# A change to a kernel

A Trainium2 kernel in raw Bass. Each change is traced through the code before it is run; then its result is given, and at the end why.

## The inputs

From the reference program:

~~~python
D_MODEL = 1024
BATCH = 1
SEQ = 256
DEPTH = 1
HG_HEADS = 4
HG_DK = 128
HG_DV = 128
HG_W = HG_HEADS * HG_DV
HG_CHUNK = 64
HG_F_MIN = 1e-6
DA_HEADS = 4
DA_DQK = 64
DA_DV = 2 * DA_DQK
DA_W = DA_HEADS * DA_DV
DA_QBLOCK = 128
MASK_VALUE = -1e30
RW_HEADS = 8
RW_DH = 64
RW_W = RW_HEADS * RW_DH
RW_LORA_W = 64
RW_LORA_A = 64
RW_LORA_G = 128
RW_IN_SIZES = (RW_W, RW_W, RW_W, RW_LORA_W, RW_LORA_A, RW_LORA_G)
RW_IN_W = 1792
RW_GN_EPS = 64e-5
IN_SIZES = (HG_HEADS * HG_DK, HG_HEADS * HG_DK, HG_W, HG_W,
            DA_HEADS * 2 * DA_DQK, DA_HEADS * 2 * DA_DQK, DA_W, RW_IN_W)
IN_W = 5376
N_BRANCH = 3
MIX_W = HG_W + DA_W + RW_W
N_EXPERTS = 16
N_GROUPS = 4
EXPERTS_PER_GROUP = 4
TOP_K = 2
D_EXPERT = 512
ALPHA = (2.0 * DEPTH) ** 0.25
BETA = (8.0 * DEPTH) ** -0.25
LN_EPS = 1e-5
RMS_EPS = 1e-6
kernel_name = "hybrid_hgrn2_diffattn_rwkv7_groupmoe_deepnorm"
_drawn_inputs = setup_inputs
def setup_inputs(seed: int = 0) -> dict:
    key = jax.random.key(seed)
    ks = iter(jax.random.split(key, 40))
    L, D = DEPTH, D_MODEL
    def nrm(shape, std):
        return std * jax.random.normal(next(ks), shape, jnp.float32)
    return {
        "x": nrm((BATCH, SEQ, D), 1.0),
        "c": nrm((BATCH, D), 1.0),
        "w_ada": nrm((L, D, 6 * D), 0.5 * D ** -0.5),
        "b_ada": nrm((L, 6 * D), 0.02),
        "w_in": nrm((L, D, IN_W), D ** -0.5),
        "hg_lb_logits": nrm((L, HG_HEADS * HG_DK), 1.0),
        "hg_norm_g": 1.0 + nrm((L, HG_DV), 0.02),
        "da_lambda": nrm((L, 4, DA_DQK), 0.1),
        "da_subln_g": 1.0 + nrm((L, DA_DV), 0.02),
        "rw_mu": jax.random.uniform(next(ks), (L, RW_IN_W), jnp.float32),
        "rw_w0": -1.0 + nrm((L, RW_W), 0.5),
        "rw_w_up": nrm((L, RW_LORA_W, RW_W), 0.1),
        "rw_a0": nrm((L, RW_W), 0.1),
        "rw_a_up": nrm((L, RW_LORA_A, RW_W), RW_LORA_A ** -0.5),
        "rw_g_up": nrm((L, RW_LORA_G, RW_W), RW_LORA_G ** -0.5),
        "rw_k_k": 0.85 + nrm((L, RW_W), 0.02),
        "rw_k_a": 1.0 + nrm((L, RW_W), 0.02),
        "rw_r_k": nrm((L, RW_HEADS, RW_DH), 0.1),
        "rw_gn_g": 1.0 + nrm((L, RW_W), 0.02),
        "rw_gn_b": nrm((L, RW_W), 0.02),
        "w_merge": nrm((L, N_BRANCH, D, D), D ** -0.5),
        "b_merge": nrm((L, N_BRANCH, D), 0.02),
        "w_branch": nrm((L, MIX_W, D), BETA * HG_W ** -0.5),
        "w_out": nrm((L, D, D), BETA * D ** -0.5),
        "ln_g": 1.0 + nrm((L, 2, D), 0.02),
        "ln_b": nrm((L, 2, D), 0.02),
        "w_router": nrm((D, N_EXPERTS), D ** -0.5),
        "router_bias": nrm((N_EXPERTS,), 0.01),
        "w_exp_gate": nrm((L, N_EXPERTS, D, D_EXPERT), D ** -0.5),
        "w_exp_up": nrm((L, N_EXPERTS, D, D_EXPERT), D ** -0.5),
        "w_exp_down": nrm((L, N_EXPERTS, D_EXPERT, D), BETA * D_EXPERT ** -0.5),
    }
def setup_inputs(seed=0):
    import zlib
    import numpy as np
    out = dict(_drawn_inputs(seed))
    spreads = {}
    factors = {'hg_norm_g': 3.818,
     'da_lambda': 2.688,
     'da_subln_g': 3.991,
     'rw_k_k': 8.0,
     'rw_k_a': 3.735,
     'rw_gn_g': 8.0,
     'rw_gn_b': 8.0,
     'b_merge': 4.056}
    for name, (base, spread) in spreads.items():
        noise = np.random.default_rng([zlib.crc32(name.encode()), seed]).standard_normal(out[name].shape)
        drawn = base * np.exp(spread * noise) if base else spread * noise
        out[name] = __import__('jax').numpy.asarray(drawn.astype(out[name].dtype))
    for name, factor in factors.items():
        out[name] = (out[name] * factor).astype(out[name].dtype)
    return out
~~~

## The kernel

This version passes the check below. Parts that the changes do not touch are left out, as marked.

~~~python
import concourse.bass as bass
from concourse import mybir
from contextlib import ExitStack
import math
F32 = mybir.dt.float32
I32 = mybir.dt.int32
ALU = mybir.AluOpType
ACT = mybir.ActivationFunctionType
AX = mybir.AxisListType
P = 128
T = 256
D = 1024
KT = D // P
# ... lines 14 to 17 left out
E = 16
FE = 512
CAP = 64
PASSES = T // CAP
PAIRS = E // 2
# ... lines 23 to 63 left out
    def wait_read(self, eng, name):
        t, full, free, k = self.at(name)
        eng.wait_ge(free, k + 1)
def build(nc, xt, w_ada, w_in, w_merge, w_branch, w_out, w_router, w_gate, w_up, w_down,
          vecs, consts, lam_row, rbias_row, rw_w_up, rw_a_up, rw_g_up, out):
    ctx = ExitStack()
    with ctx:
        def sem(name):
            return ctx.enter_context(nc.semaphore(name))
# ... lines 73 to 75 left out
        bank = [ctx.enter_context(nc.psum_tensor(f"bank{i}", [P, 512], F32)) for i in range(8)]
# ... lines 77 to 82 left out
        def tiles(ap, n):
            return ap.rearrange("p (n t) -> p n t", n=n)
# ... lines 85 to 92 left out
        xT = take(2048)
        ring.append(A[:, place[0]:place[0] + UNIT])
        uT = take(2048)
# ... lines 96 to 112 left out
        u2_s, u2_b, res_s, res_b = [smx[:, 8 * i:8 * i + 8] for i in range(4)]
# ... lines 114 to 121 left out
        def M(name):
            i = MATS.index(name)
            return cst[:, i * P:(i + 1) * P]
        def V(name, i=0, n=1):
            return vec[:, VEC_AT[name][0] + i:VEC_AT[name][0] + i + n]
        def over(m, n):
            return m.unsqueeze(1).to_broadcast([P, n, m.shape[-1]])
        LN_EXP, SIGMOID = "natural_log_exp_and_others", "sigmoid_and_others"
        proj_names = (["ada0", "adaT0"] + [f"rw{i}" for i in (6, 2, 3, 0, 1)] + ["hgf0", "hgf1", "hgq0", "hgq1", "rw4", "rw5"]
# ... lines 131 to 134 left out
                      + [f"u2t{i}" for i in range(4)] + ["rank"])
        PJ = Groups(nc, ctx, "proj", bank[0:2], proj_names)
        lev_names = [f"a{b}_{i}" for b in (64, 32, 16, 8, 4, 0) for i in range(2)]
        lev_names.insert(2, "a128")
        HD = Groups(nc, ctx, "mix", bank[6:8], lev_names + ["hgo0", "hgo1", "hgs0", "hgs1"]
# ... lines 140 to 164 left out
        RW = Groups(nc, ctx, "rwkv", bank[2:6], rw_names)
# ... lines 166 to 206 left out
        s_ready, nmax_ready, e_ready, p_ready = sem("scores_ready"), sem("negmax_ready"), sem("exp_ready"), sem("probs_ready")
        lam_ready, lam_exp = sem("lambda_sums_ready"), sem("lambda_exp_ready")
        m_ready, xt_ready, nl_ready = sem("rw_matrices_ready"), sem("rw_inverse_started"), sem("rw_level_mask_ready")
        pool_ch, dq_ready, head_ready = sem("pool_chain"), sem("attention_q_ready"), sem("head_factors_ready")
        st_ready = sem("rw_state_ready")
        go_sq, go_ln, go_d = sem("gn_squared"), sem("gn_rstd"), sem("gn_centred")
# ... lines 213 to 219 stand in the diff
        dve_ch, act_ch = sem("dve_chain"), sem("act_chain")
# ... lines 221 to 227 stand in the diff
        sig_ready, h_ready = sem("silu_ready"), sem("hidden_ready")
        hT_full, hT_ready = sem("hidden_transposed"), sem("hidden_t_ready")
        y_full, y_ready = sem("down_done"), sem("y_ready")
        comb_full, comb_added = sem("combine_done"), sem("combine_added")
# ... lines 232 to 237 stand in the diff
        HT_ = rwx_a[:, 2048:2560]
        SG = rwx_a[:, 2560:3072]
        place[0] = work0
        U2K = take(2048)
        PK = take(2048)
        PWT = take(2048)
        Y = take(1024)
        PW = gates[2]
# ... lines 246 to 257 left out
        RB = route[:, 0:E]
        rt2 = route[:, 16:20]
        scores, chosen = route[:, 20:52], route[:, 52:84]
        slot = route[:, 196:228]
# ... lines 262 to 277 left out
        def _(sp):
# ... lines 279 to 309 left out
            sp.dma_start(tiles(xT, KT), xt).then_inc(x_in, 16)
# ... lines 311 to 316 left out
            sp.dma_start(lam_sb, lam_row.to_broadcast([P, 256])).then_inc(row_in, 16)
            sp.dma_start(wr.rearrange("p (k e) -> p k e", k=KT), w_router).then_inc(row_in, 16)
            sp.dma_start(route[:, 0:E], rbias_row.to_broadcast([P, E])).then_inc(row_in, 16)
            for i in range(5, len(units)):
                load(i)
            def expert_load(s, what, e):
                w, kt = ((w_gate, KT), (w_up, KT), (w_down, FE // P))[what]
                src = w[bass.ds(e, 1), :, :, :].rearrange("e p k c -> p (e k) c")
                sp.dma_start(ring[s].rearrange("p (k c) -> p k c", k=kt), src).then_inc(slot_in[s], 16)
            def load_gates(p, odd, n):
                sp.wait_ge(gate_full, n - 1)
                for j in range(2):
                    expert_load(gate_slots[odd][j], 0, 2 * p + j)
# ... lines 330 to 341 left out
            def last_pairs(n):
                load_gates(PAIRS - 1, 1, n + 1)
                load_pair(PAIRS - 2, n)
                load_pair(PAIRS - 1, n + 1)
# ... lines 346 to 354 left out
            t, full, free, k = PJ.at("u2t3")
# ... lines 356 to 361 left out
            with sp.Fori(1, PAIRS // 2 - 1) as h:
                two_pairs(2 * h, 2 * h)
            last_pairs(PAIRS - 2)
            over_ = sp.value_load(flag_i[0:1, 0:1], min_val=0, max_val=1)
            with sp.If(over_ > 0):
                with sp.Fori(1, PASSES) as b:
                    load_gates(0, 0, b * PAIRS)
                    with sp.Fori(0, PAIRS // 2 - 1) as h:
                        two_pairs(2 * h, b * PAIRS + 2 * h)
                    last_pairs(b * PAIRS + PAIRS - 2)
            for i in range(4):
                sp.wait_ge(x2_ready, 2 * i + 2)
                sp.dma_start(out[:, 2 * i:2 * i + 2, :], tiles(uT, KT)[:, 2 * i:2 * i + 2, :]).then_inc(out_done, 16)
            sp.wait_ge(out_done, 64)
        @block.gpsimd
        def _(pool):
            n = [0]
            def link(ins):
                n[0] += 1
                ins.then_inc(pool_ch, 1)
# ... lines 382 to 384 left out
            def one_head(dst, src, head, *more):
                return nc.gpsimd.tensor_scalar(dst, src, M("pair")[:, head * 64:head * 64 + 1], *more)
            pool.wait_ge(u_ready, KT)
            nc.gpsimd.tensor_scalar(xT, xT, ALPHA, None, ALU.mult).then_inc(x_scaled, 1)
# ... lines 389 to 392 left out
            for m in range(4):
                ins = nc.gpsimd.tensor_scalar(vs3[:, m, :], vs3[:, m, :], V("mu", 8 + m), None, ALU.mult)
                ins.then_inc(pool_ch, 1)
# ... lines 396 to 403 left out
            for hf in range(2):
# ... lines 405 to 415 left out
                for i, b in enumerate(LEVELS[1:6]):
                    if i >= 2:
                        RW.wait_full(pool, f"{hf}y{LEVELS[i - 1]}_1")
                    nc.gpsimd.tensor_tensor(tiles(NL[i % 2], 8), tiles(NT, 8), over(M(f"lev{b}"), 8),
                                            ALU.mult).then_inc(nl_ready, 1)
# ... lines 421 to 441 stand in the diff
            def mod_rows(r, q):
                G = HD if r else PJ
                if q == 0:
                    G.claim(pe, f"ada{r}")
                t, full, free, n = G.at(f"ada{r}")
# ... lines 447 to 457 left out
            def mod_cols(r):
                pe.wait_ge(modrow_ready, r + 1)
                t, full = (HD if r else PJ).claim(pe, f"adaT{r}")
                for i in range(4):
                    last = nc.tensor.transpose(t[:, i * P:(i + 1) * P], modrow[:, i * P:(i + 1) * P], M("ident"))
                last.then_inc(full, 1)
            uv = tiles(uT, KT)
# ... lines 465 to 506 left out
            def head_sums(what):
                for i in range(2):
                    t, full = RW.claim(pe, f"{what}{i}")
                    mm(t[:, :], M("pair"), kk_sq[:, i * 512:(i + 1) * 512], start=True, stop=True).then_inc(full, 1)
# ... lines 511 to 557 left out
            for s in range(2):
                pe.wait_ge(osq_ready, s + 1)
                t, full = HD.claim(pe, f"hgs{s}")
                mm(t[:, :], M("ones_dv"), lvE[:, s * 512:(s + 1) * 512], start=True, stop=True).then_inc(full, 1)
# ... lines 562 to 577 left out
                    last = nc.tensor.transpose(t[:, h * P:(h + 1) * P], S8[:, 2 * h, i * P:(i + 1) * P], M("ident"))
# ... lines 579 to 602 left out
                            last = nc.tensor.transpose(t[:, o:o + P], src[:, 2 * hf + jj, s * P:(s + 1) * P], M("ident"))
# ... lines 604 to 607 left out
            for s in range(2):
                pe.wait_ge(osq_ready, 2 + s + 1)
                t, full = HD.claim(pe, f"das{s}")
                mm(t[:, :], M("ones_dv"), daSq[:, s * 512:(s + 1) * 512], start=True, stop=True).then_inc(full, 1)
            def gn_mean(hf):
                pe.wait_ge(orw_copied, hf + 1)
                t, full = RW.claim(pe, f"{hf}gm")
                mm(t[:, :], M("pair_mean"), o_rw[:, hf * 512:(hf + 1) * 512], start=True, stop=True).then_inc(full, 1)
            def gn_var(hf):
                pe.wait_ge(go_sq, hf + 1)
                t, full = RW.claim(pe, f"{hf}gv")
                mm(t[:, :], M("pair_mean"), kk_gn(hf), start=True, stop=True).then_inc(full, 1)
# ... lines 620 to 647 left out
                        last = nc.tensor.transpose(t[:, i * P:(i + 1) * P], XT[:, q:q + P], M("ident"))
# ... lines 649 to 680 left out
                                last = nc.tensor.transpose(t[:, n * P:(n + 1) * P], XT[:, q:q + P], M("ident"))
# ... lines 682 to 770 left out
            def norm_sum(t, full, src, quarter_ready, n0):
                for k in range(KT):
                    if k % 2 == 0:
                        pe.wait_ge(quarter_ready, n0 + k // 2 + 1)
                    last = mm(t[:, 0:T], M("ones_d"), tiles(src, KT)[:, k, :], start=(k == 0), stop=(k == KT - 1))
                last.then_inc(full, 1)
            norm_sum(*PJ.claim(pe, "ln1m"), xT, y1_ready, 0)
            norm_sum(*PJ.claim(pe, "ln1v"), LNT, lnsq, 0)
# ... lines 779 to 785 stand in the diff
            t, full = PJ.claim(pe, "logitT")
            for s in range(2):
                last = nc.tensor.transpose(t[:, s * E:(s + 1) * E], lgT[0:E, s * P:(s + 1) * P], M("ident")[0:E, 0:E])
            last.then_inc(full, 1)
            for i in range(4):
                t, full = PJ.claim(pe, f"u2t{i}")
                for j in range(4):
                    m = (i % 2) * 4 + j
                    last = nc.tensor.transpose(t[:, j * P:(j + 1) * P], uv[:, m, (i // 2) * P:(i // 2 + 1) * P], M("ident"))
                last.then_inc(full, 1)
            pe.wait_ge(chosen_ready, 1)
            t, full = PJ.claim(pe, "rank")
            ch = chosen.rearrange("p (b e) -> p b e", b=2)
            mm(t[:, 0:E], M("before"), ch[:, 0, :], start=True, stop=True)
            mm(t[:, E:2 * E], M("before"), ch[:, 1, :], start=True, stop=False)
            mm(t[:, E:2 * E], M("ones"), ch[:, 0, :], start=False, stop=True)
# ... lines 802 to 830 stand in the diff
                        pe.wait_ge(slot_in[s], 16 * (n if what else h) + 16 * (front_uses[s] + 1))
                    for k in range(KT):
                        for j in range(2):
                            w = ring[slots[j]].rearrange("p (k c) -> p k c", k=KT)
                            last = mm(bank[bk][j * 64:j * 64 + 64, :], xg3[:, k, j * 64:j * 64 + 64], w[:, k, :],
# ... lines 836 to 846 stand in the diff
                for half in range(2):
                    for k in range(4):
                        for j in range(2):
                            w = ring[4 + j].rearrange("p (k c) -> p k c", k=4)
# ... lines 851 to 874 stand in the diff
            with pe.If(over_ > 0):
                with pe.Fori(1, PASSES) as b:
                    one_pass(b, b * PAIRS, b * (PAIRS // 2))
            norm_sum(bank[0], ln2_sum, xT, y1_ready, 4)
            norm_sum(bank[1], ln2_sum, LNT, lnsq, 4)
        @block.scalar
        def _(act):
            n = [0]
            def link(ins):
                n[0] += 1
                ins.then_inc(act_ch, 1)
                act.wait_ge(act_ch, n[0])
            def done(ins, s, v):
                ins.then_inc(s, 1)
                act.wait_ge(s, v)
            def fn(out_, in_, f, **kw):
                return nc.scalar.activation(out_, in_, f, **kw)
            act.wait_ge(vec_in, 16)
            done(fn(condc, V("c", 0, 8), ACT.Sigmoid), cond_sig, 1)
# ... lines 894 to 896 left out
            def shift_in(*groups):
                for g in groups:
                    t, free, k = PJ.wait_full(act, f"rw{g}")
                    done(fn(rwx[:, 2 * g:2 * g + 2, 1:], tiles(t[:, :], 2), ACT.Copy), free, k)
            def copy_in(name, g, dst):
                t, free, k = PJ.wait_full(act, f"{name}{g}")
                done(fn(dst[:, g * 512:(g + 1) * 512], t[:, :], ACT.Copy), free, k)
# ... lines 904 to 908 left out
            for what, dst, v in (("lw", sig_w, "w0"), ("la", a_rw, "a0")):
                for i in range(2):
                    t, free, k = RW.wait_full(act, f"{what}{i}")
                    for j in range(2):
                        m = 2 * i + j
                        ins = fn(dst[:, m * T:(m + 1) * T], t[:, j * T:(j + 1) * T], ACT.Sigmoid, bias=V(v, m))
                        if j:
                            done(ins, free, k)
                        else:
                            link(ins)
            act.nop().then_inc(lora_done, 1)
            for i in range(2):
                t, free, k = RW.wait_full(act, f"lg{i}")
                done(fn(g_rw[:, i * 512:(i + 1) * 512], t[:, :], ACT.Copy), free, k)
# ... lines 923 to 925 left out
            for g in range(2):
                t, free, k = PJ.wait_full(act, f"hgf{g}")
                link(fn(hb0[:, g * 512:(g + 1) * 512], t[:, :], ACT.Sigmoid))
                done(fn(hk[:, g * 512:(g + 1) * 512], t[:, :], ACT.Sigmoid, scale=-1.0), free, k)
# ... lines 930 to 933 left out
            link(fn(g_inv, cs0, ACT.Exp, scale=DECAY))
            link(fn(cs0, cs0, ACT.Exp, scale=-DECAY))
            done(fn(sig_w, sig_w, ACT.Exp, scale=-DECAY), dec_ready, 1)
# ... lines 937 to 941 left out
            done(fn(kk_sq, kk_sq, ACT.Exp, scale=-0.5), kk_n, 2)
# ... lines 943 to 946 left out
            link(fn(lvE, lvE, ACT.Exp, scale=-1.0))
# ... lines 948 to 952 left out
            def level_decay(i):
                act.wait_ge(dec_in, 3 + i)
                done(fn(lvE, lvE, ACT.Exp, scale=-1.0), dec_out, 3 + i)
# ... lines 956 to 965 left out
            done(fn(lvE, lvE, ACT.Exp, scale=-1.0), dec_out, 7)
# ... lines 967 to 978 left out
            def gate_sig(b, i):
                t, free, k = PJ.wait_full(act, f"gate{b}_{i}")
                for j in range(2):
                    m = 2 * i + j
                    ins = fn(gates[b][:, m * T:(m + 1) * T], t[:, j * T:(j + 1) * T], ACT.Sigmoid, bias=V("b_merge", b * 8 + m))
                    if j:
                        done(ins, free, k)
                    else:
                        link(ins)
            S8 = tiles(att, 8)
            for i in range(8):
                if i % 2 == 0:
                    act.wait_ge(nmax_ready, i // 2 + 1)
                link(fn(S8[:, i, 0:P], S8[:, i, 0:P], ACT.Exp, bias=smx[:, i:i + 1], accum_out=smx[:, 16 + i:17 + i]))
                ins = fn(S8[:, i, P:3 * P], S8[:, i, P:3 * P], ACT.Exp, bias=smx[:, 8 + i:9 + i],
                         accum_out=smx[:, 24 + i:25 + i])
                done(ins, e_ready, i + 1)
# ... lines 996 to 999 left out
            for i in range(3):
                t, free, k = HD.wait_full(act, f"pT{i}")
                done(fn(probsT[:, i * 512:(i + 1) * 512], t[:, :], ACT.Copy), free, k)
            gate_sig(0, 2)
            for s in range(2):
                t, free, k = HD.wait_full(act, f"dao{s}")
                link(fn(tiles(o_da, 4)[:, :, s * P:(s + 1) * P], tiles(t[:, :], 4), ACT.Copy))
                done(fn(daSq[:, s * 512:(s + 1) * 512], t[:, :], ACT.Square), free, k)
                act.nop().then_inc(osq_ready, 1)
            def token_copies(hf):
                for i in range(4):
                    t, free, k = RW.wait_full(act, f"{hf}tok{i}")
                    done(fn(rw_mats(hf)[8][i], t[:, :], ACT.Copy), free, k)
# ... lines 1013 to 1015 left out
            def gn_rstd(hf):
                t, free, k = RW.wait_full(act, f"{hf}gv")
                link(fn(kk_gn(hf), t[:, :], ACT.Ln, bias=GN_EPS))
                done(fn(kk_gn(hf), kk_gn(hf), ACT.Exp, scale=-0.5), free, k)
# ... lines 1020 to 1023 left out
            for s in range(2):
                t, free, k = HD.wait_full(act, f"das{s}")
                link(fn(daR[:, s * 512:(s + 1) * 512], t[:, :], ACT.Ln, bias=RMS_EPS))
                done(fn(daR[:, s * 512:(s + 1) * 512], daR[:, s * 512:(s + 1) * 512], ACT.Exp, scale=-0.5), free, k)
# ... lines 1028 to 1030 left out
            for hf in range(2):
# ... lines 1032 to 1039 left out
                for hp in range(2):
                    t, free, k = RW.wait_full(act, f"{hf}x1_{hp}")
                    done(fn(X[:, hp * 512:(hp + 1) * 512], t[:, :], ACT.Copy), free, k)
                for i, b in enumerate(LEVELS[1:6]):
                    for hp in range(2):
                        t, free, k = RW.wait_full(act, f"{hf}y{b}_{hp}")
                        done(fn(YY[:, hp * 512:(hp + 1) * 512], t[:, :], ACT.Copy), free, k)
                    if i % 2:
                        gate_sig(1 + hf, 1 + i // 2)
                    if b < 32:
                        for hp in range(2):
                            t, free, k = RW.wait_full(act, f"{hf}xx{b}_{hp}")
                            done(fn(X[:, hp * 512:(hp + 1) * 512], t[:, :], ACT.Copy), free, k)
                for hp in range(2):
                    t, free, k = RW.wait_full(act, f"{hf}y0_{hp}")
                    done(fn(tiles(Y0, 4)[:, :, hp * 64:hp * 64 + 64], tiles(t[:, :], 4)[:, :, hp * 64:hp * 64 + 64],
                            ACT.Copy), free, k)
                for hp in range(2):
                    t, free, k = RW.wait_full(act, f"{hf}up_{hp}")
                    done(fn(tiles(UP, 4)[:, :, hp * 64:hp * 64 + 64], tiles(t[:, :], 4)[:, :, hp * 64:hp * 64 + 64],
                            ACT.Copy), free, k)
                t, free, k = RW.wait_full(act, f"{hf}wat")
                done(fn(WAT, t[:, :], ACT.Copy), free, k)
                gate_sig(1 + hf, 3)
                t, free, k = RW.wait_full(act, f"{hf}o")
                done(fn(o_rw[:, hf * 512:(hf + 1) * 512], t[:, :], ACT.Copy), free, k)
# ... lines 1066 to 1069 left out
            def squares(n0):
                for i in range(n0, n0 + 4):
                    sl = slice((i - n0) * 512, (i - n0 + 1) * 512)
                    act.wait_ge(lnd, i + 1)
                    fn(LNT[:, sl], xT[:, sl], ACT.Square).then_inc(lnsq, 1)
            squares(0)
# ... lines 1076 to 1081 stand in the diff
                if i == 1:
                    act.wait_ge(lg_exp_in, 1)
# ... lines 1084 to 1111 stand in the diff
            nc.scalar.preload_act_table_set(SIGMOID)
            one_pass(0, 0)
            act.wait_ge(flag_ready, 1)
            over_ = act.value_load(flag_i[0:1, 0:1], min_val=0, max_val=1)
            with act.If(over_ > 0):
                with act.Fori(1, PASSES) as b:
                    one_pass(b, b * PAIRS)
            nc.scalar.preload_act_table_set(LN_EXP)
            squares(4)
# ... lines 1121 to 1126 stand in the diff
            v = nc.vector
            def link(ins):
                n[0] += 1
                ins.then_inc(dve_ch, 1)
                dve.wait_ge(dve_ch, n[0])
            def done(ins, s, val):
                ins.then_inc(s, 1)
                dve.wait_ge(s, val)
            def tick(s):
                dve.nop().then_inc(s, 1)
            dve.wait_ge(vec_in, 16)
            dve.wait_ge(cond_sig, 1)
            link(v.tensor_tensor(condc, condc, V("c", 0, 8), ALU.mult))
            done(v.tensor_copy(condb.rearrange("p (k r) -> p k r", k=KT), condc.unsqueeze(2).to_broadcast([P, KT, 32])),
                 cond_ready, 1)
            done(v.tensor_tensor(lbv, V("hg_lb", 0, 4), V("hg_lb", 0, 4), ALU.subtract), lb_in, 1)
# ... lines 1143 to 1147 left out
            def mod_row(r):
                t, free, k = (HD if r else PJ).wait_full(dve, f"ada{r}")
                done(v.tensor_copy(modrow, t[:, :]), free, k)
                tick(modrow_ready)
            def mod_cols(r):
# ... lines 1153 to 1155 left out
                done(v.tensor_tensor(dst, src, V("b_ada", 16 * r, 16).rearrange("p (g i) -> p g i", g=4), ALU.add), free, k)
# ... lines 1157 to 1160 left out
            x3, u3 = tiles(xT, KT), tiles(uT, KT)
            for m in range(KT):
                done(v.tensor_scalar(u3[:, m, :], x3[:, m, :], sc1p[:, m:m + 1], modc[:, m:m + 1], ALU.mult, ALU.add),
# ... lines 1164 to 1168 left out
            def shift(*ms):
                for m in ms:
                    PJ.wait_read(dve, f"rw{m // 2}")
                    link(v.tensor_tensor(hb1[:, 0:T], rwx[:, m, 0:T], rwx[:, m, 1:], ALU.subtract))
                    link(v.scalar_tensor_tensor(rwx[:, m, 1:], hb1[:, 0:T], V("mu", m), rwx[:, m, 1:], ALU.mult, ALU.add))
            shift(12, 13)
            tick(xs_ready)
# ... lines 1176 to 1178 left out
            for j in range(4):
                link(v.tensor_scalar(kk3[:, j, :], k3[:, j, :], V("k_k", j), None, ALU.mult))
            tick(kk_ready)
# ... lines 1182 to 1192 left out
            for j in range(4):
                link(v.tensor_scalar(cs1[:, j * T:(j + 1) * T], a_rw[:, j * T:(j + 1) * T], -1.0, V("k_a", j), ALU.add, ALU.mult))
            link(v.scalar_tensor_tensor(k3, tiles(cs1, 4), 1.0, k3, ALU.add, ALU.mult))
            shift(0, 1, 2, 3)
            def rw_key_norm():
# ... lines 1198 to 1200 left out
                tick(kk_n)
            def rw_bonus_product():
# ... lines 1203 to 1205 left out
                for j in range(4):
                    link(v.tensor_scalar(sq3[:, j, :], sq3[:, j, :], V("r_k", j), None, ALU.mult))
                tick(rk_ready)
# ... lines 1209 to 1360 left out
            for hf in range(2):
# ... lines 1362 to 1367 left out
                        done(v.tensor_tensor(tiles(XT, 8), tiles(XT, 8), over(M("ident"), 8), ALU.add), xt_ready, hf + 1)
# ... lines 1369 to 1385 left out
                for c in range(NCH):
# ... lines 1387 to 1390 left out
                    if c < NCH - 1:
                        t, free, k = RW.wait_full(dve, f"{hf}s{c}")
                        nxt = tiles(ST[:, (c + 1) * 256:(c + 2) * 256], 2)
                        done(v.tensor_tensor(nxt, tiles(t[:, 0:256], 2), over(M("pair"), 2), ALU.mult), free, k)
                        link(v.tensor_tensor(nxt, nxt, tiles(ST[:, c * 256:(c + 1) * 256], 2), ALU.add))
                        for jj in range(2):
                            g = (2 * hf + jj) * 4 + c
                            ins = v.tensor_scalar(nxt[:, jj, :], nxt[:, jj, :], gend[:, g:g + 1], None, ALU.mult)
                            if jj:
                                done(ins, st_ready, 3 * hf + c + 1)
                            else:
                                link(ins)
# ... lines 1403 to 1406 left out
            link(v.tensor_tensor(u2_s, V("ln_g", 0, 8), sc2p, ALU.mult))
            link(v.tensor_tensor(u2_b, V("ln_b", 0, 8), sc2p, ALU.mult))
            link(v.tensor_tensor(u2_b, u2_b, modc[:, 24:32], ALU.add))
            link(v.tensor_scalar(res_s, V("ln_g", 0, 8), ALPHA, None, ALU.mult))
            done(v.tensor_scalar(res_b, V("ln_b", 0, 8), ALPHA, None, ALU.mult), fold_ready, 1)
            for b in range(3):
                for i in range(4):
# ... lines 1414 to 1420 left out
                    if b == 2:
                        tick(merged_ready)
# ... lines 1423 to 1427 left out
            for i in range(4):
                t, free, k = PJ.wait_full(dve, f"out{i}")
                for j in range(2):
                    m = 2 * i + j
                    ins = v.scalar_tensor_tensor(x3[:, m, :], t[:, j * T:(j + 1) * T], g1p[:, m:m + 1], x3[:, m, :],
                                                 ALU.mult, ALU.add)
                    if j:
                        done(ins, free, k)
                    else:
                        link(ins)
                tick(y1_ready)
            def centre(mean, n0):
                for i in range(4):
                    q = x3[:, 2 * i:2 * i + 2, :]
                    done(v.tensor_tensor(q, q, over(mean, 2), ALU.subtract), lnd, n0 + i + 1)
# ... lines 1443 to 1446 left out
            for i in range(4):
                q = x3[:, 2 * i:2 * i + 2, :]
                done(v.tensor_tensor(q, q, over(LNT[:, 0:T], 2), ALU.mult), xh_ready, i + 1)
            s3 = scores.rearrange("p (b e) -> p b e", b=2)
            t, free, k = PJ.wait_full(dve, "logitT")
            done(v.tensor_copy(scores, t[:, 0:2 * E]), free, k)
            link(v.tensor_reduce(rt2[:, 0:2], s3, axis=AX.X, op=ALU.max))
            done(v.tensor_tensor(s3, s3, rt2[:, 0:2].unsqueeze(2).to_broadcast([P, 2, E]), ALU.subtract), lg_exp_in, 1)
# ... lines 1455 to 1457 left out
            link(v.tensor_tensor(s3, s3, rt2[:, 2:4].unsqueeze(2).to_broadcast([P, 2, E]), ALU.mult))
            sel = route[:, 84:116]
            link(v.tensor_tensor(sel.rearrange("p (b e) -> p b e", b=2), s3, RB.unsqueeze(1).to_broadcast([P, 2, E]), ALU.add))
# ... lines 1461 to 1463 left out
            def ranks(vals, nn, out_):
# ... lines 1465 to 1467 left out
                vi = vals.unsqueeze(2).to_broadcast([P, nn, 4, 4])
                vj = vals.unsqueeze(3).to_broadcast([P, nn, 4, 4])
                link(v.tensor_tensor(b3, vi, vj, ALU.is_gt))
                link(v.tensor_tensor(c3, vi, vj, ALU.is_equal))
                link(v.tensor_tensor(c3, c3, tie.unsqueeze(1).to_broadcast([P, nn, 4, 4]), ALU.mult))
# ... lines 1473 to 1484 left out
            done(v.tensor_tensor(chosen.rearrange("p (n j) -> p n j", j=4), top2.rearrange("p (n j) -> p n j", j=4),
                                 grk.unsqueeze(2).to_broadcast([P, 8, 4]), ALU.mult), chosen_ready, 1)
            link(v.tensor_tensor(scores, scores, chosen, ALU.mult))
            link(v.tensor_reduce(rt2[:, 0:2], s3, axis=AX.X, op=ALU.add))
            link(v.reciprocal(rt2[:, 2:4], rt2[:, 0:2]))
            link(v.tensor_tensor(s3, s3, rt2[:, 2:4].unsqueeze(2).to_broadcast([P, 2, E]), ALU.mult))
            t, free, k = PJ.wait_full(dve, "rank")
            link(v.tensor_reduce(rt2[:, 0:1], t[:, 2 * E:3 * E], axis=AX.X, op=ALU.max))
            done(v.scalar_tensor_tensor(slot, t[:, 0:2 * E], 1.0, chosen, ALU.add, ALU.mult), free, k)
            link(v.tensor_scalar(slot, slot, -1.0, None, ALU.add))
# ... lines 1495 to 1509 stand in the diff
                dve.wait_ge(up_full, n_ + 1)
                done(v.tensor_tensor(HH, bank[3][:, :], HM, ALU.mult), h_ready, n_ + 1)
# ... lines 1512 to 1518 stand in the diff
                with dve.Fori(0, PAIRS) as p:
                    pair(n0 + p)
            one_pass(0, 0)
            over_ = dve.value_load(flag_i[0:1, 0:1], min_val=0, max_val=1)
            with dve.If(over_ > 0):
                with dve.Fori(1, PASSES) as b:
                    one_pass(b, b * PAIRS)
            a3 = tiles(ACC, KT)
            dve.wait_ge(res_ready, KT)
            for m in range(KT):
                ins = v.scalar_tensor_tensor(x3[:, m, :], a3[:, m, :], g2p[:, m:m + 1], x3[:, m, :], ALU.mult, ALU.add)
                if m % 2:
                    done(ins, y1_ready, 4 + m // 2 + 1)
                else:
                    link(ins)
            dve.wait_ge(ln2_sum, 1)
            centre(bank[0][:, 0:T], 4)
            dve.wait_ge(lnr, 1)
            for m in range(KT):
                done(v.scalar_tensor_tensor(u3[:, m, :], x3[:, m, :], V("ln_g", 8 + m), LNT[:, 0:T], ALU.mult, ALU.mult),
                     scaled_ready, m + 1)
_INS = ["xt", "w_ada", "w_in", "w_merge", "w_branch", "w_out", "w_router", "w_gate", "w_up", "w_down",
        "vecs", "consts", "lam_row", "rbias_row", "rw_w_up", "rw_a_up", "rw_g_up"]
def _constants():
# ... lines 1543 to 1546 left out
    m = {"ident": s == t, "ones_d": np.full((P, P), 1.0 / D), "ones_dv": np.full((P, P), 1.0 / P),
         "pair": same(64), "pair_mean": same(64) / 64.0, "ones": np.ones((P, P)),
# ... lines 1549 to 1553 left out
    iota = np.broadcast_to(np.arange(CAP), (P, CAP))
    j4 = np.arange(4)
    tie = np.broadcast_to((j4[None, :] < j4[:, None]).reshape(1, 16), (P, 16))
    return np.concatenate([np.asarray(m[n], np.float32) for n in MATS] + [dist, iota, tie], 1).astype(np.float32)
def kernel(**inputs):
# ... lines 1559 to 1565 left out
    parts = {"c": a["c"], "b_ada": a["b_ada"], "hg_lb": a["hg_lb_logits"], "hg_norm": a["hg_norm_g"],
             "da_subln": a["da_subln_g"], "mu": a["rw_mu"], "w0": a["rw_w0"], "a0": a["rw_a0"], "k_k": a["rw_k_k"],
             "k_a": a["rw_k_a"], "r_k": a["rw_r_k"], "gn_g": a["rw_gn_g"], "gn_b": a["rw_gn_b"],
             "b_merge": a["b_merge"], "ln_g": a["ln_g"], "ln_b": a["ln_b"]}
    arrays = {
        "xt": by_channel(a["x"][0].T), "w_ada": by_channel(a["w_ada"][0]), "w_in": by_channel(a["w_in"][0]),
        "w_merge": a["w_merge"][0].reshape(3, KT, P, D), "w_branch": by_channel(a["w_branch"][0]),
        "w_out": by_channel(a["w_out"][0]), "w_router": by_channel(a["w_router"]),
        "w_gate": a["w_exp_gate"][0].reshape(E, KT, P, FE), "w_up": a["w_exp_up"][0].reshape(E, KT, P, FE),
        "w_down": a["w_exp_down"][0].reshape(E, FE // P, P, D),
        "vecs": np.concatenate([cols(parts[n]) for n, _ in VECS], 1), "consts": _constants(),
        "lam_row": a["da_lambda"].reshape(1, 256), "rbias_row": a["router_bias"].reshape(1, E),
# ... lines 1578 to 1591 left out
    return np.ascontiguousarray(r.results[0]["out_t"].reshape(D, T).T).reshape(1, T, D)
~~~

## The check

Each version is built for the chip and then run in the instruction-level simulator with its race detector on. The run must end, and the outputs must be finite and agree with the reference within bounds. A version can fail by a data race, a semaphore race, a deadlock, NaN or inf, wrong values, a read of memory that it has not written, or a refusal by the build. The simulator fills memory that was never written with NaN and refuses most reads of bytes that still belong to an earlier tile.

## Change 1, to the kernel above

~~~diff
--- before.py
+++ after.py
@@ -213,7 +213,7 @@
         orw_copied = sem("rw_out_copied")
         merged_ready = sem("merged_ready")
         y1_ready, lnd, lnsq, lnr = sem("ln_in_ready"), sem("ln_centred"), sem("ln_squared"), sem("ln_rstd")
-        u2_ready = sem("u2_ready")
+        u2_even, u2_odd = sem("u2_even_tiles"), sem("u2_odd_tiles")
         lg_exp_in, lg_exp = sem("router_shifted"), sem("router_exp")
         chosen_ready = sem("chosen_ready")
         flag_ready = sem("flag_ready")
@@ -221,7 +221,7 @@
         x2_ready = sem("result_ready")
         v_ready, hog_sig, x_scaled, scaled_ready, fold_ready, xh_ready, res_ready = (sem("v_ready"), sem("hg_out_gate_sigmoid"), sem("x_scaled"), sem("result_scaled"), sem("norm_factors_ready"),
                                                                 sem("xhat_ready"), sem("residual_ready"))
-        pick_ready = sem("picks_ready")
+        pick_ready, pw_ready = sem("picks_ready"), sem("weighted_picks_ready")
         pw_full, pw_copied = sem("pick_transposes_done"), sem("pick_transposes_copied")
         xg_full, xg_ready = sem("gather_done"), sem("gathered_ready")
         gate_full, up_full = sem("gate_done"), sem("up_done")
@@ -232,6 +232,7 @@
         moe_ch = sem("moe_dve_chain")
         blk_ch = sem("moe_pass_chain")
         gate_slots = ((0, 1), (6, 7))
+        comb_bank = (bank[7], bank[4])
         XG = rwx_a[:, 0:1024]
         HM = rwx_a[:, 1024:1536]
         HH = rwx_a[:, 1536:2048]
@@ -421,21 +422,18 @@
                     pool.wait_ge(nl_ready, 5 * hf + i + 1)
             x3, u3 = tiles(xT, KT), tiles(uT, KT)
             pool.wait_ge(fold_ready, 1)
-            for m in range(KT):
-                if m % 2 == 0:
-                    pool.wait_ge(xh_ready, m // 2 + 1)
+            for m in range(0, KT, 2):
+                pool.wait_ge(xh_ready, m // 2 + 1)
                 nc.gpsimd.tensor_scalar(u3[:, m, :], x3[:, m, :], u2_s[:, m:m + 1], u2_b[:, m:m + 1], ALU.mult,
-                                        ALU.add).then_inc(u2_ready, 1)
+                                        ALU.add).then_inc(u2_even, 1)
             t, full, free, k = PJ.at("out3")
             pool.wait_ge(full, k + 1)
             nc.gpsimd.memset(ACC, 0.0).then_inc(comb_added, 1)
-            pool.wait_ge(u2_ready, KT)
+            pool.wait_ge(u2_even, KT // 2)
+            pool.wait_ge(u2_odd, KT // 2)
             for m in range(KT):
                 nc.gpsimd.tensor_scalar(x3[:, m, :], x3[:, m, :], res_s[:, m:m + 1], res_b[:, m:m + 1], ALU.mult,
                                         ALU.add).then_inc(res_ready, 1)
-            for m in range(KT):
-                pool.wait_ge(scaled_ready, m + 1)
-                nc.gpsimd.tensor_scalar(u3[:, m, :], u3[:, m, :], V("ln_b", 8 + m), None, ALU.add).then_inc(x2_ready, 1)
         @block.tensor
         def _(pe):
             mm = nc.tensor.matmul
@@ -779,7 +777,7 @@
             pe.wait_ge(row_in, 48)
             t, full = PJ.claim(pe, "logit")
             for k in range(KT):
-                pe.wait_ge(u2_ready, k + 1)
+                pe.wait_ge((u2_even, u2_odd)[k % 2], k // 2 + 1)
                 last = mm(t[0:E, 0:T], wr[:, k * E:(k + 1) * E], uv[:, k, :], start=(k == 0), stop=(k == KT - 1))
             last.then_inc(full, 1)
             PJ.wait_read(pe, "logit")
@@ -802,29 +800,26 @@
             mm(t[:, 2 * E:3 * E], M("ones"), ch[:, 0, :], start=True, stop=False)
             mm(t[:, 2 * E:3 * E], M("ones"), ch[:, 1, :], start=False, stop=True).then_inc(full, 1)
             PWv = PW.rearrange("p (b n s) -> p b n s", b=2, n=PAIRS)
-            def picks(b):
-                pe.wait_ge(pick_ready, b + 1)
+            def transpose_picks(b):
+                pe.wait_ge(pw_ready, b + 1)
                 for f in range(4):
                     for j in range(2):
                         for s in range(2):
                             o = (2 * j + s) * P
-                            last = nc.tensor.transpose(bank[2 + f][:, o:o + P], PWv[:, s, 2 * f + j, :], M("ident"))
+                            last = nc.tensor.transpose(bank[4 + f][:, o:o + P], PWv[:, s, 2 * f + j, :], M("ident"))
                     last.then_inc(pw_full, 1)
-                pe.wait_ge(pw_copied, 4 * b + 4)
-            def gather(p, n):
+            def gather(p, n, half):
                 if not isinstance(n, int) or n > 0:
                     pe.wait_ge(xg_ready, 2 * n)
-                for half in range(2):
-                    for j in range(4):
-                        m = half * 4 + j
-                        for s in range(2):
-                            last = mm(bank[half][:, j * P:(j + 1) * P], U2K[:, s * D + m * P:s * D + (m + 1) * P],
-                                      PK[:, bass.ds(s * 1024 + p * P, P)], start=(s == 0), stop=(s == 1))
-                    last.then_inc(xg_full, 1)
+                for j in range(4):
+                    m = half * 4 + j
+                    for s in range(2):
+                        last = mm(bank[half][:, j * P:(j + 1) * P], U2K[:, s * D + m * P:s * D + (m + 1) * P],
+                                  PK[:, bass.ds(s * 1024 + p * P, P)], start=(s == 0), stop=(s == 1))
+                last.then_inc(xg_full, 1)
             xg3, hT3 = tiles(XG, KT), tiles(HT_, 4)
-            def pair(p, n, h, odd, more):
+            def pair(p, n, h, odd, more, b):
                 pe.wait_ge(xg_ready, 2 * n + 2)
-                pe.wait_ge(comb_added, 4 * n + 1)
                 for what, bk, done_ in ((0, 2, gate_full), (1, 3, up_full)):
                     slots = (2, 3) if what else gate_slots[odd]
                     for s in slots:
@@ -836,11 +831,14 @@
                                       start=(k == 0), stop=(k == KT - 1))
                     last.then_inc(done_, 1)
                 if more:
-                    gather(p + 1, n + 1)
+                    gather(p + 1, n + 1, 0)
                 pe.wait_ge(h_ready, n + 1)
+                pe.wait_ge(comb_added, 4 * n + 1)
                 for k in range(4):
                     last = nc.tensor.transpose(bank[4][:, k * P:(k + 1) * P], HH[:, k * P:(k + 1) * P], M("ident"))
                 last.then_inc(hT_full, 1)
+                if more:
+                    gather(p + 1, n + 1, 1)
                 pe.wait_ge(hT_ready, n + 1)
                 for j in range(2):
                     pe.wait_ge(slot_in[4 + j], 16 * n + 16 * (front_uses[4 + j] + 1))
@@ -851,24 +849,28 @@
                             last = mm(bank[5 + half][j * 64:j * 64 + 64, :], hT3[:, k, j * 64:j * 64 + 64],
                                       w[:, k, half * 512:(half + 1) * 512], start=(k == 0), stop=(k == 3))
                     last.then_inc(y_full, 1)
-                pe.wait_ge(y_ready, 2 * n + 2)
+                pe.wait_ge(pw_copied, 4 * b + 4)
                 for i in range(4):
+                    if i % 2 == 0:
+                        pe.wait_ge(y_ready, 2 * n + i // 2 + 1)
                     if i >= 2:
                         pe.wait_ge(comb_added, 4 * n + i)
-                    bk = bank[7] if i % 2 == 0 else bank[2]
+                    bk = comb_bank[i % 2]
                     for j in range(2):
                         m = 2 * i + j
                         last = mm(bk[:, j * T:(j + 1) * T], Y[:, m * P:(m + 1) * P], PWT[:, bass.ds(p * T, T)],
                                   start=True, stop=True)
                     last.then_inc(comb_full, 1)
             def one_pass(b, n0, h0):
-                picks(b)
-                gather(0, n0)
+                pe.wait_ge(pick_ready, 2 * b + 1)
+                gather(0, n0, 0)
+                gather(0, n0, 1)
+                transpose_picks(b)
                 with pe.Fori(0, PAIRS // 2 - 1) as h:
-                    pair(2 * h, n0 + 2 * h, h0 + h, 0, True)
-                    pair(2 * h + 1, n0 + 2 * h + 1, h0 + h, 1, True)
-                pair(PAIRS - 2, n0 + PAIRS - 2, h0 + PAIRS // 2 - 1, 0, True)
-                pair(PAIRS - 1, n0 + PAIRS - 1, h0 + PAIRS // 2 - 1, 1, False)
+                    pair(2 * h, n0 + 2 * h, h0 + h, 0, True, b)
+                    pair(2 * h + 1, n0 + 2 * h + 1, h0 + h, 1, True, b)
+                pair(PAIRS - 2, n0 + PAIRS - 2, h0 + PAIRS // 2 - 1, 0, True, b)
+                pair(PAIRS - 1, n0 + PAIRS - 1, h0 + PAIRS // 2 - 1, 1, False, b)
             one_pass(0, 0, 0)
             pe.wait_ge(flag_ready, 1)
             over_ = pe.value_load(flag_i[0:1, 0:1], min_val=0, max_val=1)
@@ -1076,6 +1078,10 @@
             t, free, k = PJ.wait_full(act, "ln1v")
             link(fn(LNT[:, 0:T], t[:, 0:T], ACT.Ln, bias=LN_EPS))
             done(fn(LNT[:, 0:T], LNT[:, 0:T], ACT.Exp, scale=-0.5), free, k)
+            for m in range(1, KT, 2):
+                act.wait_ge(xh_ready, m // 2 + 1)
+                fn(tiles(uT, KT)[:, m, :], tiles(xT, KT)[:, m, :], ACT.Identity, bias=u2_b[:, m:m + 1],
+                   scale=u2_s[:, m:m + 1]).then_inc(u2_odd, 1)
             t, free, k = PJ.wait_full(act, "logit")
             done(fn(lgT[0:E, :], t[0:E, 0:T], ACT.Copy), free, k)
             for i in range(4):
@@ -1084,28 +1090,28 @@
                     done(fn(scores, scores, ACT.Exp), lg_exp, 1)
                 t, free, k = PJ.wait_full(act, f"u2t{i}")
                 done(fn(U2K[:, i * 512:(i + 1) * 512], t[:, :], ACT.Copy), free, k)
-            def picks(b):
-                for f in range(4):
-                    act.wait_ge(pw_full, 4 * b + f + 1)
-                    done(fn(PWT[:, f * 512:(f + 1) * 512], bank[2 + f][:, :], ACT.Copy), pw_copied, 4 * b + f + 1)
-            def gathered(n):
-                for half in range(2):
-                    act.wait_ge(xg_full, 2 * n + half + 1)
-                    done(fn(XG[:, half * 512:(half + 1) * 512], bank[half][:, :], ACT.Copy), xg_ready, 2 * n + half + 1)
+            def gathered(n, half):
+                act.wait_ge(xg_full, 2 * n + half + 1)
+                done(fn(XG[:, half * 512:(half + 1) * 512], bank[half][:, :], ACT.Copy), xg_ready, 2 * n + half + 1)
             def pair(n, more):
                 act.wait_ge(gate_full, n + 1)
                 done(fn(SG, bank[2][:, :], ACT.Sigmoid), sig_ready, n + 1)
                 if more:
                     act.wait_ge(up_full, n + 1)
-                    gathered(n + 1)
+                    gathered(n + 1, 0)
                 act.wait_ge(hT_full, n + 1)
                 done(fn(HT_, bank[4][:, :], ACT.Copy), hT_ready, n + 1)
+                if more:
+                    gathered(n + 1, 1)
                 for half in range(2):
                     act.wait_ge(y_full, 2 * n + half + 1)
                     done(fn(Y[:, half * 512:(half + 1) * 512], bank[5 + half][:, :], ACT.Copy), y_ready, 2 * n + half + 1)
             def one_pass(b, n0):
-                picks(b)
-                gathered(n0)
+                gathered(n0, 0)
+                gathered(n0, 1)
+                for f in range(4):
+                    act.wait_ge(pw_full, 4 * b + f + 1)
+                    done(fn(PWT[:, f * 512:(f + 1) * 512], bank[4 + f][:, :], ACT.Copy), pw_copied, 4 * b + f + 1)
                 with act.Fori(0, PAIRS - 1) as p:
                     pair(n0 + p, True)
                 pair(n0 + PAIRS - 1, False)
@@ -1121,6 +1127,9 @@
             act.wait_ge(ln2_sum, 2)
             link(fn(LNT[:, 0:T], bank[1][:, 0:T], ACT.Ln, bias=LN_EPS))
             done(fn(LNT[:, 0:T], LNT[:, 0:T], ACT.Exp, scale=-0.5), lnr, 1)
+            for m in range(KT):
+                act.wait_ge(scaled_ready, m + 1)
+                fn(tiles(uT, KT)[:, m, :], tiles(uT, KT)[:, m, :], ACT.Identity, bias=V("ln_b", 8 + m)).then_inc(x2_ready, 1)
         @block.vector
         def _(dve):
             n = [0]
@@ -1495,15 +1504,21 @@
             done(v.tensor_scalar(flag_i[0:1, 0:1], rt2[0:1, 0:1], float(CAP), None, ALU.is_gt), flag_ready, 1)
             iota = cst[:, IOTA0:IOTA0 + CAP]
             def picks(b):
+                step = [7 * b]
+                def chain(ins):
+                    step[0] = step[0] + 1
+                    done(ins, blk_ch, step[0])
+                wt, sl = [[x[:, s * E:(s + 1) * E] for s in range(2)] for x in (scores, slot)]
+                pk, pw = [[x[:, s * 1024:(s + 1) * 1024].rearrange("p (e j) -> p e j", e=E) for s in range(2)] for x in (PK, PW)]
+                for e0, e1 in ((0, 2), (2, E)):
+                    for s in range(2):
+                        chain(v.tensor_tensor(pk[s][:, e0:e1], over(iota, e1 - e0),
+                                              sl[s][:, e0:e1].unsqueeze(2).to_broadcast([P, e1 - e0, CAP]), ALU.is_equal))
+                    tick(pick_ready)
                 for s in range(2):
-                    pk = PK[:, s * 1024:(s + 1) * 1024].rearrange("p (e j) -> p e j", e=E)
-                    pw = PW[:, s * 1024:(s + 1) * 1024].rearrange("p (e j) -> p e j", e=E)
-                    sl = slot[:, s * E:(s + 1) * E].unsqueeze(2).to_broadcast([P, E, CAP])
-                    wt = scores[:, s * E:(s + 1) * E].unsqueeze(2).to_broadcast([P, E, CAP])
-                    done(v.tensor_tensor(pk, over(iota, E), sl, ALU.is_equal), blk_ch, 5 * b + 2 * s + 1)
-                    done(v.tensor_tensor(pw, pk, wt, ALU.mult), blk_ch, 5 * b + 2 * s + 2)
-                done(v.tensor_scalar(slot, slot, -float(CAP), None, ALU.add), blk_ch, 5 * b + 5)
-                tick(pick_ready)
+                    chain(v.tensor_tensor(pw[s], pk[s], wt[s].unsqueeze(2).to_broadcast([P, E, CAP]), ALU.mult))
+                tick(pw_ready)
+                chain(v.tensor_scalar(slot, slot, -float(CAP), None, ALU.add))
             def pair(n_):
                 dve.wait_ge(sig_ready, n_ + 1)
                 done(v.tensor_tensor(HM, bank[2][:, :], SG, ALU.mult), moe_ch, n_ + 1)
@@ -1512,7 +1527,7 @@
                 for i in range(4):
                     dve.wait_ge(comb_full, 4 * n_ + i + 1)
                     a_ = ACC[:, i * 512:(i + 1) * 512]
-                    bk = bank[7] if i % 2 == 0 else bank[2]
+                    bk = comb_bank[i % 2]
                     done(v.tensor_tensor(a_, a_, bk[:, :], ALU.add), comb_added, 4 * n_ + i + 2)
             def one_pass(b, n0):
                 picks(b)
~~~

### Trace

**1. Hunks, in order.**
- Semaphores: `u2_ready` becomes `u2_even`, `u2_odd`; `pw_ready` is new; `comb_bank = (bank[7], bank[4])`.
- Pool: writes only even tiles of `u3`, waits for both halves before rescaling `x3`, and loses the final `ln_b` add.
- PE: logit waits on the parity semaphore. `picks` becomes `transpose_picks` on banks 4 to 7. `gather` is split by half, `pair` reordered, and `one_pass` gathers before transposing.
- ACT: odd tiles of `u3`, split `gathered`, PWT copies moved after the first gathers, final `ln_b` add.
- DVE: `picks` builds experts 0 and 1 first, ticks `pick_ready` twice and `pw_ready` once, and chains seven steps; combine uses `comb_bank`.

**2. Split of u2.** Does ACT read `u2_b` and `u2_s` before DVE writes them? ACT waits `xh_ready, m // 2 + 1`. DVE's `xh_ready` increments come after `done(... res_b ..., fold_ready, 1)` in program order, and that waits for completion. PE waits `k // 2 + 1` on the matching parity: k=0 even 1, k=3 odd 2, k=7 odd 4. Pool's in-place `x3` write waits 4 and 4, so ACT's reads of `x3` are finished. `Identity` with `[P,1]` SBUF bias and scale is legal, and the Trainium skill's ScalarE page lists identity-type fillers in every table set. Closed.

**3. Final add on ACT.** `act.wait_ge(scaled_ready, m + 1)` precedes each in-place `uT` tile, and SP waits `x2_ready, 2 * i + 2`. ACT is the only incrementer. Order holds.

**4. DVE picks counts.** Four `is_equal`, two `mult`, one subtraction: seven `chain` calls, matching `7 * b`. In pass 0 the waits are 1 to 7; in pass 1, 8 to 14. `pick_ready` reaches 1 after experts 0 and 1, which is exactly PK columns 0 to 127 and 1024 to 1151, the columns that `gather(0, ...)` reads. Pair 1 reads columns 128 onward, after PE has passed `pw_ready, b + 1`. The nop ticks follow completion waits. PK and PW rewrites in pass b+1 follow DVE's wait on the last `comb_full`. Closed.

**5. Combine and hidden banks.** Bank 4 holds the hidden transpose, then combine i=1 and i=3. The transpose for pair n waits `comb_added, 4 * n + 1`: the memset gives 1 and four adds per pair give 4n+1, so pair n-1 is drained. Combine i=1 follows PE's `hT_ready` wait, so ACT has read bank 4. Combine i=3 waits 4n+3, the value of the i=1 add. Banks 2 and 3 for pair n+1 come after PE waited `h_ready, n + 1`, which covers both DVE reads and, through `sig_ready`, ACT's read.

**6. PWT copies against pair 0.** Could bank 4 to 6 be rewritten before ACT's PWT copies end, since `pw_copied` is awaited only before the combine? The hidden transpose waits `h_ready, n + 1`; that needs `sig_ready`, which ACT raises only after its four `done(... pw_copied ...)`. Closed for banks 4 to 6, and bank 7 has the explicit wait.

**7. Gather handshake in the loop.** `gather(p + 1, n + 1, half)` waits `xg_ready, 2n+2`, and ACT refills XG half 0 after `up_full, n + 1` and half 1 after `hT_full`. Both lie after PE's gate and up reads. For n=0 and n=7 the order on PE (gather 0, transpose, gather 1) mirrors ACT's, with no cycle; the last pair has `more` False.

**8. The removed wait at the start of pass 0.** The old `picks` ended with `pe.wait_ge(pw_copied, 4 * b + 4)` before the first gather. ACT raised `pw_copied` after its loop that copies `u2t0` to `u2t3` into `U2K`, so that wait also ordered U2K. The new order is `pe.wait_ge(pick_ready, 2 * b + 1)`, `gather(0, n0, 0)`, `gather(0, n0, 1)`, then `transpose_picks`. With n0=0 the test `if not isinstance(n, int) or n > 0` skips the only wait inside `gather`.

Question: what then orders PE's read of `U2K` after ACT's `fn(U2K[:, i * 512:(i + 1) * 512], t[:, :], ACT.Copy)`?
- Half 0 reads m=0 to 3: columns 0 to 511 (i=0) and 1024 to 1535 (i=2).
- Half 1 reads m=4 to 7: columns 512 to 1023 (i=1) and 1536 to 2047 (i=3).

**9. Which copies are ordered by other routes?** `PJ` has two banks and consecutive names `u2t0` to `u2t3`, `rank`. With alternating banks, claiming `u2t2` needs `u2t0` freed, `u2t3` needs `u2t1`, and `rank` needs `u2t2`. Nothing later claims `u2t3`'s bank. The body of `Groups` is left out; alternation is read from its use.

Does `pick_ready` carry it indirectly? It comes from DVE. DVE's printed dependences there are `logitT`, the router exponential and `rank`. ACT does the exponential at `if i == 1:`, ahead of the `u2t1` copy, so it can order at most the `u2t0` copy. Rank depends on PE's `chosen_ready`, another DVE event. None follows the i=3 copy. SP consults `u2t3`, but the first gather waits on no ring slot. The left-out DVE lines in the router ranking show no sign of an ACT dependence.

**10. Consequence.** In half 1, s=1, m=4 to 7, PE reads U2K columns 1536 to 2047 with no happens-before edge from ACT's write. The same gathers also overwrite banks 0 and 1, one of which is `u2t3`'s bank that ACT is reading; that is a same-bank unordered pair as well. The Trainium skill's overview says engines run in parallel and synchronize only through semaphores. The many DVE steps before picks make the copy likely to finish in time, but time is not an order.

In passes b ≥ 1 the gather waits `xg_ready, 2 * n`, raised by ACT after all copies, so only pass 0 is exposed.

**11. Weighing.** Counts, banks within the loop, operands and handshakes hold. The one fault is the dropped transitive order on `u2t3`. Values would probably be right under usual timing, so the expected first report is the race detector's, on U2K or on the projection bank, at the first gather of pass 0. The remaining doubt is an unseen wait in the left-out lines.

Verdict before the run: it fails with a data race (chance of passing: 10 in 100).

### Result

The version failed with a data race.

~~~text
PsumBankConflict: PSUM bank conflict (core 0): PE WRITE(bank0) and the earlier Activation READ(bank0) both use PSUM bank 0, partitions 0-31, and nothing orders them: the earlier instruction is Activation instruction #196 and engine PE is only synchronized with Activation instructions through #195.
Prior Instruction I-4017 : ACT Activation wait:S[proj_full0]>=30 out=[dt.float32@arena_set+42494:[[53200, 128], [1, 512]]] in=[dt.float32@bank0_set:[[512, 128], [1, 512]], 0, 1, 0] func=ActivationFunctionType.Copy  update:S[proj_read0]++1
Current Instruction I-2350 :  PE Matmult wait:S[picks_ready]>=1 out=[dt.float32@bank0_set:[[512, 128], [1, 128]]] in=[dt.float32@arena_set+43006:[[53200, 128], [1, 128]], dt.float32@arena_set+40958:[[53200, 128], [1, 128]]] start_tensor_calc=True stop_tensor_calc=False tile_size=(128, 128) tile_position=(0, 0) 
~~~

## Trying a fix

Steps 8 to 10 found this fault. Activation #196 is the `u2t3` copy, 1536 columns above 40958 in `U2K`. The Matmult is the first of `gather(0, n0, 0)`, so bank 0 trips before half 1 reads `U2K`. One `u2t3` wait before pass 0 covers both hazards.

~~~diff
--- before.py
+++ after.py
@@ -872,4 +872,5 @@
                 pair(PAIRS - 2, n0 + PAIRS - 2, h0 + PAIRS // 2 - 1, 0, True, b)
                 pair(PAIRS - 1, n0 + PAIRS - 1, h0 + PAIRS // 2 - 1, 1, False, b)
+            PJ.wait_read(pe, "u2t3")
             one_pass(0, 0, 0)
             pe.wait_ge(flag_ready, 1)
~~~

`wait_read` makes PE wait for the `proj_read0` increment that the `u2t3` copy raises, so ACT has finished reading bank 0 and writing `U2K` before the first gather. That copy needs only transposes PE has already issued, so no cycle arises, and no count changes. The retained risk is a fault hidden behind this one; the traced handshakes of the split gathers, the weighted picks and the combine banks show none. Chance of passing: 90 in 100.

The patched version passed the check.

The run confirms that the one added wait passes; the patched version was not run on a chip. It cures the fault and keeps every part of the change. PE's first gather gives up only its overlap with the `u2t3` copy, which bank 0 rules out anyway. In the forecast, "needs only transposes" is false: ACT first passes `act.wait_ge(lg_exp_in, 1)`, a DVE event, but DVE raises it without needing the gather, so no cycle follows.

## Why change 1 failed

The deciding rule, from the message and the Trainium skill's PSUM page, is that two engines' accesses to one bank and quadrant need an order. Before the change, `pe.wait_ge(pw_copied, 4 * b + 4)` gave it, since ACT raises `pw_copied` after its `u2t` copies. A chip can be harmed: an overlap raises `PSUM_COLLISION`, and a write before the read corrupts `U2K`. How often DVE's long chain hides this was not measured.

The trace in hindsight. Right outcome and cause. Step 8 decided it, by listing what went with the removed `pw_copied` wait; steps 9 and 10 followed it to `u2t3`. Recounted and found to hold: the seven chain steps of step 4, the `comb_added` values of step 5 and the column ranges of step 8.

Step 9 took the alternation of `Groups`, whose body is left out except for `wait_read`, from its use; the banks and the order in the message agree with it. Step 9 is wrong to call the router exponential a printed dependence of DVE, because no DVE wait on `lg_exp` is printed, and lines that are left out cannot show whether they depend on ACT. Step 7 gives the order with two gathers for n=7 too, but there `more` is False, as the step itself adds, and neither gather runs. Step 11 doubted unseen waits, and the message settles that none orders the copy. It also left open whether `U2K` or the bank would be reported: the bank came first, at gather half 0. The patched version's wait covers the unordered `U2K` read as well.

To carry over. When a first stage is moved ahead of a wait on another engine's later work, list every earlier read and write that wait ordered transitively, including reads of the banks the moved stage overwrites, and check the first pass, where a conditional wait may be skipped.
